# A change to a kernel

A Trainium2 kernel in Tile. Each change is traced through the code before it is run; then its result is given, and at the end why.

## The inputs

From the reference program:

~~~python
D_MODEL = 1024
BATCH = 1
SEQ = 1024
DEPTH = 1
DEC_BATCH = 1
DEC_SEQ = 32
PAST_LEN = 512
CHUNK = 64
N_HEADS = 16
HEAD_DIM = 64
ATTN_WIDTH = N_HEADS * HEAD_DIM
CONV_WIDTH = D_MODEL
CONV_K = 31
CONV_HIST = CONV_K - 1
Q_BLOCK = 128
EPS = 1e-6
OFF_Q = 0
OFF_K = OFF_Q + ATTN_WIDTH
OFF_V = OFF_K + ATTN_WIDTH
OFF_F = OFF_V + ATTN_WIDTH
OFF_GA = OFF_F + N_HEADS
OFF_UA = OFF_GA + ATTN_WIDTH
OFF_UB = OFF_UA + CONV_WIDTH
OFF_GB = OFF_UB + CONV_WIDTH
OFF_MA = OFF_GB + CONV_WIDTH
OFF_MB = OFF_MA + D_MODEL
IN_WIDTH = OFF_MB + D_MODEL
kernel_name = "fox_conformer_gated_hybrid_step"
_drawn_inputs = setup_inputs
def setup_inputs(seed: int = 0) -> dict:
    key = jax.random.key(seed)
    ks = jax.random.split(key, 20)
    nrm = lambda k, shape, scale: jax.random.normal(k, shape, jnp.float32) * scale
    return {
        "x_prompt": nrm(ks[0], (BATCH, SEQ, D_MODEL), 1.0),
        "x_sample": nrm(ks[1], (DEC_BATCH, DEC_SEQ, D_MODEL), 1.0),
        "cache_k": nrm(ks[2], (DEPTH, DEC_BATCH, PAST_LEN, N_HEADS, HEAD_DIM), 1.0),
        "cache_v": nrm(ks[3], (DEPTH, DEC_BATCH, PAST_LEN, N_HEADS, HEAD_DIM), 1.0),
        "cache_logf": jax.nn.log_sigmoid(nrm(ks[4], (DEPTH, DEC_BATCH, PAST_LEN, N_HEADS), 1.0) + 2.5),
        "state_conv": nrm(ks[5], (DEPTH, DEC_BATCH, CONV_HIST, CONV_WIDTH), 0.5),
        "norm_g": 1.0 + nrm(ks[6], (DEPTH, D_MODEL), 0.02),
        "w_in": nrm(ks[7], (DEPTH, D_MODEL, IN_WIDTH), D_MODEL ** -0.5),
        "b_f": jax.random.uniform(ks[8], (DEPTH, N_HEADS), jnp.float32, 1.0, 4.0),
        "q_g": 1.0 + nrm(ks[9], (DEPTH, HEAD_DIM), 0.02),
        "k_g": 1.0 + nrm(ks[10], (DEPTH, HEAD_DIM), 0.02),
        "w_dw": nrm(ks[11], (DEPTH, CONV_K, CONV_WIDTH), CONV_K ** -0.5),
        "b_dw": nrm(ks[12], (DEPTH, CONV_WIDTH), 0.02),
        "ln_g": 1.0 + nrm(ks[13], (DEPTH, CONV_WIDTH), 0.02),
        "ln_b": nrm(ks[14], (DEPTH, CONV_WIDTH), 0.02),
        "w_pa": nrm(ks[15], (DEPTH, ATTN_WIDTH, D_MODEL), ATTN_WIDTH ** -0.5),
        "w_pb": nrm(ks[16], (DEPTH, CONV_WIDTH, D_MODEL), CONV_WIDTH ** -0.5),
        "w_out": nrm(ks[17], (DEPTH, D_MODEL, D_MODEL), D_MODEL ** -0.5),
    }
def setup_inputs(seed=0):
    import zlib
    import numpy as np
    out = dict(_drawn_inputs(seed))
    spreads = {}
    factors = {'cache_logf': 6.42, 'q_g': 8.0, 'b_dw': 7.667, 'ln_g': 8.0, 'ln_b': 8.0}
    for name, (base, spread) in spreads.items():
        noise = np.random.default_rng([zlib.crc32(name.encode()), seed]).standard_normal(out[name].shape)
        drawn = base * np.exp(spread * noise) if base else spread * noise
        out[name] = __import__('jax').numpy.asarray(drawn.astype(out[name].dtype))
    for name, factor in factors.items():
        out[name] = (out[name] * factor).astype(out[name].dtype)
    return out
~~~

## The kernel

This version passes the check below. Parts that the changes do not touch are left out, as marked.

~~~python
from contextlib import ExitStack
import numpy as np
import concourse.bass as bass
import concourse.tile as tile
from concourse import mybir
F32 = mybir.dt.float32
F32R = mybir.dt.float32r
BF16 = mybir.dt.bfloat16
AF = mybir.ActivationFunctionType
ALU = mybir.AluOpType
AX = mybir.AxisListType
D = 1024
T = 1024
TS = 32
TT = T + TS
# ... lines 16 to 18 left out
KT = 8
# ... lines 20 to 24 left out
LNEXP = "natural_log_exp_and_others"
R_U, R_V, R_T, R_S = 0.3, 0.25, 0.3, 0.15
HB = 264
HT = 2 * HB
# ... lines 29 to 32 left out
VC = 260
GROUPS = ("ua", "ub", "ga", "ma", "k", "q", "gb", "mb")
OUTW = ("pb", "pa", "out")
WIDX = {(g, f): i * 8 + f for i, g in enumerate(GROUPS + OUTW) for f in range(8)}
V_NG, V_BDW, V_LNG, V_LNB, V_QG, V_KG, V_WDW, V_BF = 0, 8, 16, 24, 32, 33, 34, 282
# ... lines 38 to 42 left out
def build(tc, xT, xt, wv, wf, ckT, cv, clT, stT, vec, cst, yT, kT, vO, lfO, cpT, csT):
    nc = tc.nc
    es = ExitStack()
    PS = bass.MemoryType.PSUM
    def pool(name, bufs=1, stack=es, **kw):
        return stack.enter_context(tc.tile_pool(name=name, bufs=bufs, reuse_waits="tile", **kw))
# ... lines 49 to 56 left out
    s_g = {g: dram.tile([8, 128, TT], F32, name=f"s_{g}") for g in ("ma", "mb", "ga", "gb")}
# ... lines 58 to 61 left out
    cp = pool("cp")
# ... lines 63 to 65 left out
    rawp = []
    wps = []
    def f32(ap):
        return ap.bitcast(F32)
    def load_raw(key, offset=2000):
        with tc.high_priority(offset=offset):
            rawp.append(rawp.pop(0))
            raw = rawp[-1].tile([128, KT, 128], F32, name="raw", tag="raw", bufs=1)
            nc.sync.dma_start(raw, wf[WIDX[key]])
        return raw
    def split_w(raw, offset=2000):
        with tc.high_priority(offset=offset):
            wh = wps[0].tile([128, KT, 128], F32R, name="wh", tag="wh")
            nc.scalar.copy(wh, raw)
            wl = wps[0].tile([128, KT, 128], F32R, name="wl", tag="wl")
            for k0, k1 in WSP:
                nc.gpsimd.tensor_sub(wl[:, k0:k1, :], raw[:, k0:k1, :], f32(wh[:, k0:k1, :]))
        return wh, wl
    def mms(ps, w, rh, rl, sl, kts=range(KT), first=True, last=True):
        wh, wl = w
        n, N = 0, 3 * len(kts)
        for kt in kts:
            for a, b in ((wh, rh), (wl, rh), (wh, rl)):
                nc.tensor.matmul(ps, a[:, kt, :], b(kt, sl), start=(first and n == 0), stop=(last and n == N - 1))
# ... lines 90 to 93 left out
    chores = []
    pace = {"tick": 0, "n": 0, "rate": 0.0, "credit": 0.0}
    def later(n, fn):
        pace["n"] += 1
        late.append((pace["tick"] + n, pace["n"], fn))
        late.sort(key=lambda e: e[:2])
    def beat():
        pace["tick"] += 1
        while late and late[0][0] <= pace["tick"]:
            late.pop(0)[2]()
        if taps or chores:
            pace["credit"] += pace["rate"]
        while pace["credit"] >= 0 and (taps or chores):
            if chores:
                cost, fn = chores.pop(0)
                fn()
            else:
                cost = taps.pop(0)() or 1.0
            pace["credit"] -= cost
    plan = []
    split = {}
# ... lines 115 to 122 stand in the diff
        for c in range(3):
            ps = pspool.tile([128, CH], F32, name="pj", tag="pj")
            for kt in range(KT):
                mms(ps, w, rh, rl, csl(c), range(kt, kt + 1), kt == 0, kt == KT - 1)
                beat()
                if (c, kt) == (0, 5) and not split:
                    fetch()
                if kt < KT - 1:
                    yield False
            with tc.high_priority(offset=4000):
                evac(c, csl(c), ps)
            yield True
    def proj(*a):
        for _ in steps(*a):
            pass
    xp = pool("xp")
    xh = xp.tile([128, KT, TT], F32R, name="xh", tag="h")
    xl = xp.tile([128, KT, TT], F32R, name="xl", tag="l")
    X = lambda kt, sl: xh[:, kt, sl]
    XL = lambda kt, sl: xl[:, kt, sl]
    pps = ExitStack()
    pq = pool("pq", 1, stack=pps, space=PS)
    pjA = pool("pjA", 4, stack=pps, space=PS)
    class Banks:
        n = 0
        def tile(self, *a, **k):
            self.n += 1
            return (pq if self.n % 5 == 4 else pjA).tile(*a, **k)
    pj = Banks()
    st = pool("st", 2, stack=pps, space=PS)
    tr = pool("tr", 1, stack=pps, space=PS)
    pcv = ExitStack()
    cvp = pool("cvp", 2, stack=pcv, side="right")
    pwp = ExitStack()
    wps.append(pool("wp", 2, stack=pwp, side="right"))
    rawp.append(wps[0])
    us = {}
    taps = []
    pend = []
    def pump(n):
        for _ in range(min(n, len(taps))):
            taps.pop(0)()
    PCS = ((0, T, 0), (T + 30, TS, T))
# ... lines 166 to 172 stand in the diff
                pm = st.tile([128, 512], F32, name="psh", tag="st")
                for a, b in pieces(c * CH, CH):
                    o = slice(b.start - 30, b.stop - 30)
                    nc.tensor.matmul(pm[:, a], ones, y[:, o], start=True, stop=True)
                nc.scalar.mul(shift[:, csl(c)], pm[:, :CH], 1.0 / 128)
        nc.sync.dma_start(s_m, shift)
        sides["shift"] = shift
    def kept(f, y):
        nc.sync.dma_start(s_y[f, :, :T], y[:, :T])
        nc.sync.dma_start(s_y[f, :, T:], y[:, T + 30:])
    def from_shift(f, y):
        shift = sides["shift"]
        for o, n, a in PCS:
            nc.vector.tensor_sub(y[:, o:o + n], y[:, o:o + n], shift[:, a:a + n])
    def into_sums(f, y):
        for o, n, a in PCS:
# ... lines 189 to 202 left out
    def conv_taps(f):
        u = us.pop(f)
        def tap(i):
            w = vec_t[:, V_WDW + f * KC + i:V_WDW + f * KC + i + 1]
            if i == 0:
                y = sides["y", f] = cvp.tile([128, CW], F32, name="y", tag="y")
# ... lines 209 to 216 left out
        taps.extend(items[:4] + pend + items[4:])
# ... lines 218 to 222 left out
    def u_tile(f):
        while f > 1 and ("done", f - 2) not in sides:
            pump(1)
        u = us[f] = cvp.tile([128, UW], F32, name="u", tag="u")
# ... lines 227 to 234 left out
    def u_steps(f, pj):
        u = u_tile(f)
        def ev_ub(c, sl, ps):
            for a, b in pieces(c * CH, CH):
                nc.scalar.copy(u[:, b], ps[:, a])
# ... lines 240 to 245 left out
        for g, ev in (("ub", ev_ub), ("ua", ev_ua)):
            for _ in steps((g, f), X, XL, pj, ev):
                yield
        u_done(f)
    def u_proj(*a, **k):
        for _ in u_steps(*a, **k):
            pass
    xi = ExitStack()
    xip = pool("xip", 1, stack=xi, side="right")
    vec_t = cp.tile([128, NV], F32, name="vec_t")
# ... lines 256 to 261 left out
    order = ExitStack()
    E = mybir.EngineType
    order.enter_context(tc.manual_schedule(engines={E.PE, E.DVE, E.Activation}))
    raws = [xip.tile([128, KT, 128], F32, name="raw0", tag="raw0", bufs=2) for _ in range(2)]
    with tc.high_priority(offset=9000):
# ... lines 267 to 269 left out
        nc.sync.dma_start(raws[0], wf[WIDX["ub", 0]])
        nc.sync.dma_start(vec_t, vec)
        nc.sync.dma_start(raws[1], wf[WIDX["ua", 0]])
# ... lines 273 to 282 left out
    eps_t = cp.tile([128, 1], F32, name="eps_t")
    nc.vector.memset(eps_t, EPS)
    ident = cp.tile([128, 128], F32, name="ident")
    smask = cp.tile([128, TS], F32, name="smask")
    cmask = cp.tile([128, 128], F32, name="cmask")
    bones = cp.tile([128, 128], F32R, name="bones", tag="ob")
    qg8 = cp.tile([128, 1], F32, name="qg8")
    qs_t = cp.tile([128, 8, TS], F32, name="qs_t")
    ks_t = cp.tile([128, 8, TS], F32, name="ks_t")
    os_t = cp.tile([128, 8, TS], F32, name="os_t")
    rs9 = cp.tile([128, 9], F32, name="rs9")
    cq = cp.tile([128, 4], F32, name="cq")
    nc.vector.memset(rs9, 1.0)
    nc.scalar.preload_act_table_set(LNEXP)
# ... lines 297 to 300 left out
    half = slice(0, D // 2), slice(D // 2, D)
    rows = lambda t: min(128, TT - 128 * t)
    def squares(t, act=True, sl=slice(0, D), acc=None):
        r = rows(t)
        acc = rs9[:r, t:t + 1] if acc is None else acc
        sq = xip.tile([128, D], F32, name="sq", tag="sq", bufs=2)[:r, sl]
        x = xtok[t][:r, sl]
        if act:
            nc.scalar.activation(sq, x, AF.Square, accum_out=acc)
        else:
            nc.vector.scalar_tensor_tensor(sq, x, 1.0, x, op0=ALU.mult, op1=ALU.mult, accum_out=acc)
# ... lines 312 to 318 left out
    def scale(t, h, pool=False):
        r = rows(t)
        x, f = xtok[t][:r, half[h]], rs9[:r, t:t + 1]
# ... lines 322 to 326 left out
    def x_split(c, ws, u, jobs):
        o, n = XCH[c]
        sl = slice(o, o + n)
        pss = [pj.tile([128, 512], F32, name="pj", tag="pj") for _ in range(2)]
        def project(kt):
            for w, ps in zip(ws, pss):
                mms(ps[:, :n], w, X, XL, sl, range(kt, kt + 1), kt == 0, kt == KT - 1)
            if kt == KT - 1:
                for a, b in pieces(o, n):
                    nc.scalar.copy(u[:, b], pss[0][:, a])
# ... lines 337 to 342 left out
        for kt in range(KT):
            pt = tr.tile([128, 512], F32, name="ptx", tag="tr") if kt % 3 == 2 else st.tile([128, 512], F32, name="ptx", tag="st")
            for j in range((n + 127) // 128):
                r = min(128, n - 128 * j)
                nc.tensor.transpose(pt[:, 128 * j:128 * j + r],
                                    xtok[o // 128 + j][:r, 128 * kt:128 * kt + 128], ident[:r, :r])
            nc.scalar.mul(xh[:, kt, sl], pt[:, :n], vcol(V_NG, kt))
            nc.vector.scalar_tensor_tensor(xl[:, kt, sl], pt[:, :n], vcol(V_NG, kt), f32(xh[:, kt, sl]),
# ... lines 351 to 353 left out
            behind.append(lambda kt=kt: project(kt))
            if len(behind) > 2:
                behind.pop(0)()
# ... lines 357 to 359 left out
    ws0 = [[xip.tile([128, KT, 128], F32R, name=a, tag=a, bufs=2) for a in ("wh0", "wl0")] for _ in range(2)]
    def high(i, p):
        ks = slice(*WSP[p])
        nc.scalar.copy(ws0[i][0][:, ks, :], raws[i][:, ks, :])
    def low(i, p, eng):
        ks = slice(*WSP[p])
        eng.tensor_sub(ws0[i][1][:, ks, :], raws[i][:, ks, :], f32(ws0[i][0][:, ks, :]))
    part = cp.tile([128, 1], F32, name="part")
    squares(0)
    squares(1, sl=half[0])
    squares(1, False, half[1], part)
    nc.vector.tensor_add(rs9[:, 1:2], rs9[:, 1:2], part)
    step = root(0, 2)
    high(0, 0)
    step()
    scale(0, 0)
    scale(1, 0, True)
    scale(1, 1, True)
    scale(0, 1)
    high(1, 0)
    low(0, 0, nc.vector)
    steps_of = {}
    def rooted(t0, nt):
        steps_of[t0] = root(t0, nt)
    def consts():
        nc.vector.tensor_copy(smask, cst_t[:, C_SM:C_SM + TS])
# ... lines 386 to 392 stand in the diff
        1: [lambda: high(1, 1), lambda: low(1, 1, V), lambda: high(0, 2), lambda: low(0, 2, G)],
        2: [lambda: high(1, 2), lambda: low(1, 2, G), lambda: squares(2)],
        3: [lambda: squares(3), lambda: squares(4, False)],
        4: [lambda: rooted(2, 3)],
        5: [lambda: steps_of[2](), lambda: scale(2, 0), lambda: scale(3, 0, True), lambda: scale(4, 0)],
        6: [lambda: scale(3, 1, True), lambda: scale(2, 1)],
        7: [lambda: scale(4, 1)]})
    x_split(1, ws0, u0, {
        0: [lambda: squares(5), lambda: squares(6, False)],
        1: [lambda: squares(7)],
        2: [lambda: squares(8)],
        3: [lambda: rooted(5, 4)],
        4: [lambda: steps_of[5](), lambda: scale(5, 0), lambda: scale(6, 0, True)],
        5: [lambda: scale(7, 0), lambda: scale(8, 0), lambda: scale(6, 1, True)],
        6: [lambda: scale(5, 1), lambda: scale(7, 1)],
        7: [lambda: scale(8, 1)]})
    x_split(2, ws0, u0, {1: [fetch], 3: [consts], 5: [fetch]})
# ... lines 410 to 417 stand in the diff
    pvw = ExitStack()
    vp = pool("vp", 2, stack=pvw, side="right")
    xsm = vp.tile([128, KT, TS], F32, name="xsm", bufs=1)
    nc.vector.tensor_add(xsm, f32(xh[:, :, T:]), f32(xl[:, :, T:]))
    def split_v(c):
        wh2, wl2, raws2 = [], [], []
        for hf in range(2):
            with tc.high_priority(offset=1500):
                raw = vp.tile([128, 4, VC], F32, name="vraw", tag="vraw", bufs=2)
                nc.sync.dma_start(raw, wv[c, :, hf * 4:hf * 4 + 4, :])
                wh = vp.tile([128, 4, VC], F32R, name="vwh", tag="vwh", bufs=4)
                nc.scalar.copy(wh, raw)
                wl = vp.tile([128, 4, VC], F32R, name="vwl", tag="vwl", bufs=4)
                for k in (0, 2):
                    nc.gpsimd.tensor_sub(wl[:, k:k + 2, :], raw[:, k:k + 2, :], f32(wh[:, k:k + 2, :]))
            wh2.append(wh)
            wl2.append(wl)
            raws2.append(raw)
        def running():
            ps = pj.tile([128, 512], F32, name="pjs", tag="pj")
# ... lines 438 to 441 left out
            pace["credit"] -= 1.3
            later(4, lambda: gathered(ps))
        def gathered(ps):
            v4 = vp.tile([TS, 4, VC], F32, name="v4", tag="v4", bufs=1)
            for j in range(4):
                nc.scalar.copy(v4[:, j, :], ps[32 * j:32 * j + 32, :VC])
            vs = vp.tile([TS, VC], F32, name="vs", tag="vs", bufs=1)
# ... lines 449 to 452 left out
        later(14, running)
        return wh2, wl2
    pace["rate"] = R_U
    u_proj(1, pj)
    for c in range(4):
        if c == 2:
            while ("done", 0) not in sides:
# ... lines 460 to 463 left out
            later(6, shifted)
        pace["rate"] = R_V
        wh2, wl2 = split.pop(("v", c))
        for t in range(8):
            ps = pj.tile([128, 512], F32, name="pjv", tag="pj")
            n = 0
            for kt in range(KT):
                sl = slice(t * 128, t * 128 + 128)
                wh, wl = wh2[kt // 4][:, kt % 4, :], wl2[kt // 4][:, kt % 4, :]
                for a, b in ((xh[:, kt, sl], wh), (xl[:, kt, sl], wh), (xh[:, kt, sl], wl)):
# ... lines 474 to 476 left out
            if t == 2:
                fetch()
            vf = vp.tile([128, 256], F32, name="vf", tag="vf", bufs=6)
            nc.scalar.copy(vf, ps[:, :256])
            vb = vp.tile([128, 4, 128], F32R, name="vb", tag="vb", bufs=5)
            nc.scalar.copy(vb[:, :, 0:64], ps[:, :256].rearrange("p (h d) -> p h d", h=4))
            nc.scalar.copy(z[:, t, 4 * c:4 * c + 4], ps[:, 256:260])
            nc.sync.dma_start(vO[t * 128:t * 128 + 128, 256 * c:256 * c + 256], vf)
            def low(ps=ps, vb=vb, t=t, c=c):
                nc.vector.tensor_sub(vb[:, :, 64:128], ps[:, :256].rearrange("p (h d) -> p h d", h=4),
                                     f32(vb[:, :, 0:64]))
                nc.sync.dma_start(s_v[t, :, 4 * c:4 * c + 4, :], f32(vb))
            later(3, low)
    pvw.close()
    pst = ExitStack()
    pt = pool("pt", 1, stack=pst)
# ... lines 493 to 518 stand in the diff
        if e:
            pairs += [("ub", e, "ua", e)]
        if i == 5:
            pairs += [("gb", 4, "gb", 5)]
    pairs += [("gb", 6, "gb", 7)] + [("ga", f, "ga", f + 1) for f in range(0, 8, 2)]
    NP = len(pairs)
    BP = 56
    LEAD = 22
    W = {}
    S0 = [0]
    def at(t, fn):
        later(t - pace["tick"], fn)
    def raws_of(i):
        if i >= NP:
            return
        g, f, g2, f2 = pairs[i]
        with tc.high_priority(offset=2500):
            w = W[i] = {}
            for a, key in (("a", (g, f)), ("b", (g2, f2))):
                w[a] = pw.tile([128, KT, 128], F32, name="raw" + a, tag="raw" + a, bufs=2)
                nc.sync.dma_start(w[a], wf[WIDX[key]])
            w["a11"], w["a12"] = w["a"][:, 0:4, :], w["a"][:, 4:8, :]
            w["a21"], w["a22"] = w["b"][:, 0:4, :], w["b"][:, 4:8, :]
    def w_sum(i, dst, x, y, own=None):
        w = W[i]
        if own:
            w[dst] = pw.tile([128, 4, 128], F32, name=own, tag=own)
        else:
# ... lines 547 to 553 stand in the diff
            wl = pw.tile([128, 4, 128], F32R, name="swl", tag="swl", bufs=4)
            nc.gpsimd.tensor_sub(wl, raw, f32(wh))
        W[i][k] = wh, wl
    def prepare(i):
        if i >= NP:
            return
        s = S0[0] + i * BP
# ... lines 561 to 571 stand in the diff
    def x_block(k0, s):
        return tuple((lambda kt, c, a=a: a[:, k0 + kt, s.start + c * HB:s.start + c * HB + HB]) for a in (xh, xl))
# ... lines 574 to 613 stand in the diff
        return ap.rearrange("p (c n) -> p c n", c=2)
    def tile_t():
        return ev.tile([128, HT], F32, name="t", tag="t", bufs=3)
    def mul_u(u, half, a, b):
        if half:
            nc.vector.tensor_mul(u[:, 30 + HT:30 + T], a[:, :T - HT], b[:, :T - HT])
            nc.vector.tensor_mul(u[:, 60 + T:60 + T + TS], a[:, T - HT:], b[:, T - HT:])
        else:
            nc.vector.tensor_mul(u[:, 30:30 + HT], a, b)
    class Gates:
        def __init__(self, s, g, f, g2, f2):
            self.rows = (g, f), (g2, f2)
            self.fn = AF.Silu if g[0] == "g" else None
        def block(self, r, half, put):
            t = tile_t()
            put(t)
            g, f = self.rows[r]
            if self.fn is not None:
                nc.scalar.activation(t, t, self.fn)
            nc.sync.dma_start(s_g[g][f, :, HI if half else LO], t)
        def c11(self, b):
            t = tile_t()
            if self.fn is None:
                nc.scalar.copy(two(t), b)
            else:
                nc.scalar.activation(two(t), b, self.fn)
            g, f = self.rows[0]
            nc.sync.dma_start(s_g[g][f, :, LO], t)
    class Inputs:
# ... lines 643 to 645 left out
        def block(self, r, half, put):
            if not half:
                self.u = u = u_tile(self.f)
                put(u[:, 30:30 + HT])
                nc.vector.tensor_mul(u[:, 30:30 + HT], u[:, 30:30 + HT], self.sig)
                return
            t = tile_t()
            put(t)
            if r:
                self.ua = t
                return
            nc.scalar.activation(t, t, AF.Sigmoid)
            def end():
                mul_u(self.u, 1, self.ua, t)
                u_done(self.f)
            later(3, end)
        def c11(self, b):
            self.sig = tile_t()
            nc.scalar.activation(two(self.sig), b, AF.Sigmoid)
    class Keys:
# ... lines 666 to 668 left out
        def tile(self, r):
            if r not in self.n:
                self.n[r] = kqps[0].tile([128, TT], F32, name="qn", tag=f"qn{r}")
            return self.n[r]
        def block(self, r, half, put):
            sl = HI if half else LO
            put(self.tile(r)[:, sl])
            self.norm(r, half)
        def c11(self, b):
            nc.scalar.copy(two(self.tile(0)[:, LO]), b)
            self.norm(0, 0)
        def norm(self, r, half):
            f, qn = self.f, self.tile(r)
            gv, dst, smp = (qg8, s_q, qs_t) if r else (vec_t[:, V_KG:V_KG + 1], s_k, ks_t)
            sl = HI if half else LO
            o = sl.start
            n = T - HT if half else HT
# ... lines 686 to 691 stand in the diff
                nc.scalar.copy(s[1], s[2])
            def low():
                nc.vector.tensor_sub(s[0], s[2], f32(s[1]))
            def root():
                pm = bank()
                for c in range(2):
                    cs = slice(c * HB, c * HB + HB)
                    nc.tensor.matmul(pm[:, c, :HB], bones, s[1][:, cs], start=True, stop=False)
                    nc.tensor.matmul(pm[:, c, :HB], bones, s[0][:, cs], start=False, stop=True)
                s[2] = ri = kqps[0].tile([128, HT], F32, name="sf", tag="sf", bufs=1)
                nc.scalar.activation(two(ri), pm[:, :, :HB], AF.Ln, bias=eps_t, scale=1.0 / HD)
                nc.scalar.activation(ri, ri, AF.Exp, scale=-0.5)
            def scaled():
                nc.vector.scalar_tensor_tensor(qn[:, sl], qn[:, sl], gv, s[2], op0=ALU.mult, op1=ALU.mult)
            def out():
                nc.scalar.copy(s[1][:, :n], qn[:, o:o + n])
                nc.gpsimd.tensor_sub(s[0][:, :n], qn[:, o:o + n], f32(s[1][:, :n]))
                nc.sync.dma_start(dst[0, f * 128:(f + 1) * 128, o:o + n], f32(s[1][:, :n]))
                nc.sync.dma_start(dst[1, f * 128:(f + 1) * 128, o:o + n], f32(s[0][:, :n]))
                if not r:
                    nc.sync.dma_start(kT[f, :, sl], qn[:, sl])
                if half:
                    nc.gpsimd.tensor_scalar(smp[:, f, :], qn[:, T:TT], 1.0, 1.0, op0=ALU.mult, op1=ALU.mult)
            for d, fn in ((0, square), (3, low), (15 if (r, half) == (1, 1) else 22, root), (22 if (r, half) == (1, 1) else 28, scaled), (32, out)):
                at(t0 + d, fn)
    KIND = {"k": Keys, "ub": Inputs}
    def products(i):
        s = S0[0] + i * BP
        assert pace["tick"] == s
        prepare(i + 1)
        at(s + 34, lambda: raws_of(i + 2))
        p = KIND.get(pairs[i][0], Gates)(s, *pairs[i])
        ps = {}
        kept = {}
        def p1_out():
            kept["v"] = ev.tile([128, HT], F32, name="v", tag="v")
            nc.scalar.copy(two(kept["v"]), ps[0])
        def n2_out():
            kept["n"] = ev.tile([128, HT], F32, name="n", tag="n")
            nc.vector.tensor_sub(two(kept["n"]), ps[1], two(kept["v"]))
        def v3_out():
            nc.vector.tensor_add(two(kept["v"]), ps[2], two(kept["n"]))
        def c22(t):
            nc.vector.tensor_sub(two(t), two(kept["v"]), ps[3])
        def c21(t):
            nc.vector.tensor_add(two(t), ps[2], two(kept["n"]))
# ... lines 738 to 746 stand in the diff
                ps[b] = bank("ABCD"[b])[:, :, :HB]
            for c in range(2):
                for kt in range(4):
                    for n, (a, x) in enumerate(((wh, oh), (wl, oh), (wh, ol))):
                        nc.tensor.matmul(ps[b][:, c, :], a[:, kt, :], x(kt, c), start=(first and kt == 0 and n == 0),
                                         stop=(kt == 3 and n == 2), skip_group_check=not first)
                    beat()
        del W[i]
    NZ = 9 * H
    zf = z.rearrange("p a b -> p (a b)")
    def small(name):
        return fps[0].tile([128, NZ], F32, name=name, tag=name)
    def log_sigmoid():
        fps.append(pool("fp", 1, stack=pfp, side="right"))
        lf = fps[0].tile([128, 9, H], F32, name="lf")
        lff = lf.rearrange("p a b -> p (a b)")
        az, ee, s2, ac = small("az"), small("ee"), small("s2"), small("ac")
        V = nc.vector
        ops = [
# ... lines 766 to 771 left out
            lambda: V.tensor_mul(s2, ee, ee),
            lambda: V.tensor_scalar(ac, s2, 1.0 / 17, None, op0=ALU.mult),
        ]
        for m in range(7, 0, -1):
            ops.append(lambda m=m: V.scalar_tensor_tensor(ac, ac, 1.0 / (2 * m + 1), s2, op0=ALU.add, op1=ALU.mult))
# ... lines 777 to 782 left out
        chores.extend([(0.3, op) for op in ops])
        sides["lf"] = lf
    def forget_sums():
        lf = sides["lf"]
        lfT = fps[0].tile([H, TT], F32, name="lfT")
        def turned(c):
            pt = bank()[:, 0, :]
            for t in range(4 * c, min(4 * c + 4, 9)):
                r = 128 if t < 8 else TS
                nc.tensor.transpose(pt[:H, (t % 4) * 128:(t % 4) * 128 + r], lf[:r, t, :], ident[:r, :r])
            w = min(512, TT - c * 512)
            nc.vector.tensor_copy(lfT[:, c * 512:c * 512 + w], pt[:H, :w])
            if c == 2:
                forget_rows(lfT)
        for c in range(3):
            later(8 * c, lambda c=c: turned(c))
    def forget_rows(lfT):
# ... lines 800 to 817 left out
        def out():
            for i in range(2):
                nc.sync.dma_start(s_aq[:, i, :].rearrange("h (a n) -> h a n", n=128),
                                  mn.unsqueeze(1).broadcast_to([H, 8, 128]))
                nc.sync.dma_start(s_ak[:, 2 + i, :], f32(on16))
            for i, rw in enumerate((ch, cl)):
                nc.sync.dma_start(s_aq[:, 2 + i, :], f32(rw))
                nc.sync.dma_start(s_ak[:, i, :], f32(rw))
            for h in range(H):
                nc.sync.dma_start(cq[32 * (h % 4):32 * (h % 4) + 32, h // 4:h // 4 + 1],
                                  s_cs[h, PAST:].rearrange("(n o) -> n o", o=1))
        chores.extend(ops + [(0.0, out)])
    def to_keys():
        while chores:
            chores.pop(0)[1]()
        pfp.close()
        kqps.append(pool("kqp", 1, stack=pkq, side="right"))
    def tables_again():
# ... lines 836 to 846 stand in the diff
            nc.scalar.mul(two(mean[:, sl]), over_channels(mean, half), 1.0 / D)
        def spread(half):
            sl = HI if half else LO
            t = tile_t()
            nc.scalar.activation(t, mean[:, sl], AF.Square)
            pm = over_channels(rstd, half)
            nc.vector.scalar_tensor_tensor(two(rstd[:, sl]), pm, 1.0 / D, two(t), op0=ALU.mult, op1=ALU.subtract)
            nc.vector.tensor_scalar(rstd[:, sl], rstd[:, sl], EPS, None, op0=ALU.add)
        def root(half):
            sl = HI if half else LO
            v, y, w = rstd[:, sl], tile_t(), tile_t()
            nc.scalar.activation(y, v, AF.Ln)
            nc.scalar.activation(y, y, AF.Exp, scale=-0.5)
            nc.vector.tensor_copy(w, v)
            newton(v, w, y)
            nc.vector.tensor_add(mean[:, sl], mean[:, sl], shift[:, sl])
# ... lines 863 to 872 left out
            hs = slice(64 * h, 64 * h + 64)
            nc.sync.dma_start(f32(QB[0:64]), s_q[1, hs, :])
            nc.sync.dma_start(f32(QB[64:128]), s_q[0, hs, :])
            nc.sync.dma_start(f32(KB[0:64]), s_k[0, hs, :])
            nc.sync.dma_start(f32(KB[64:128]), s_k[1, hs, :])
            nc.sync.dma_start(f32(QA[0:64]), s_q[0, hs, :])
            nc.sync.dma_start(f32(QA[64:68]), s_aq[h])
            nc.sync.dma_start(f32(KA[0:64]), s_k[0, hs, :])
            nc.sync.dma_start(f32(KA[64:68]), s_ak[h])
            if h == 0:
                self.load_v()
        def load_v(self):
            h = self.h
            self.V = self.pool.tile([128, 8, 128], F32R, name="V", tag="V", bufs=1)
            nc.sync.dma_start(f32(self.V), s_v[:, :, h, :].rearrange("b t d -> t b d"))
    p2 = ExitStack()
# ... lines 889 to 903 stand in the diff
        print('taps left', len(taps))
        pump(len(taps))
    lns = s + (NP - 5) * BP
    at(lns + 18, ln_begin)
    for n, d in enumerate((36, 44, 80, 88, 94, 102)):
        at(lns + d, lambda n=n: ln[n]())
    def to_heads():
        pkq.close()
        pcv.close()
        hps.append(pool("hp0", 1, stack=p2, side="right"))
        heads[0].load()
        cps.append(pool("cpl", 2, stack=pcl, side="right"))
    def c_tile(f, t):
        b = {}
        def load():
            b["y"], b["g"] = y, g = [cps[0].tile([128, TT], F32, name=a, tag=a) for a in ("y3", "g3")]
            nc.sync.dma_start(y, s_y[f])
            nc.sync.dma_start(g, s_g["gb"][f])
        def norm():
            nc.vector.tensor_sub(b["y"], b["y"], mean)
            nc.vector.tensor_mul(b["y"], b["y"], rstd)
        def silu():
            nc.scalar.activation(b["y"], b["y"], AF.Silu, bias=vcol(V_LNB, f), scale=vcol(V_LNG, f))
        def out():
            nc.vector.tensor_mul(b["y"], b["y"], b["g"])
            nc.sync.dma_start(s_y[f], b["y"])
        for d, fn in ((0, load), (20, norm), (27, silu), (31, out)):
            at(t + d, fn)
# ... lines 932 to 938 stand in the diff
    while late:
        pace["tick"] += 1
        while late and late[0][0] <= pace["tick"]:
            late.pop(0)[2]()
    assert not taps and not chores
    tables_again()
    order.close()
    pcl.close()
    pst.close()
    es.enter_context(tc.manual_schedule(engines={E.PE}))
    wps[:] = [pool("wpB", 2)]
    rawp[:] = wps
    pq = pool("pq", 1, space=PS)
    sg = pool("sg")
    psS = pool("psS", 2, stack=p2, space=PS)
    psT = pool("psT", 3, stack=p2, space=PS)
    hps.append(pool("hp1", 1, stack=p2, side="right"))
    ap = pool("ap", 2, stack=p2, side="right")
    c_h = xp.tile([128, KT, TT], F32R, name="c_h", tag="h")
    c_l = xp.tile([128, KT, TT], F32R, name="c_l", tag="l")
    def c_half(f):
        c = ap.tile([128, TT], F32, name="c3", tag="c3")
        nc.sync.dma_start(c, s_y[f])
        nc.scalar.copy(c_h[:, f, :], c)
        nc.gpsimd.tensor_sub(c_l[:, f, :], c, f32(c_h[:, f, :]))
    def pb_steps(f):
        def ev(c, sl, ps):
# ... lines 966 to 971 left out
        return steps(("pb", f), lambda kt, sl: c_h[:, kt, sl], lambda kt, sl: c_l[:, kt, sl], pq, ev)
# ... lines 973 to 976 left out
    plan.extend(("pb", f) for f in range(1, 8))
    left = [8 * 24]
    def fill(n, whole=False):
        for _ in range(n):
# ... lines 981 to 983 left out
    class Sample:
# ... lines 985 to 1014 left out
        def turn(self):
# ... lines 1016 to 1020 left out
            pt = psT.tile([128, 512], F32, name="ptr2", tag="T")
            for b in range(4):
                nc.tensor.transpose(pt[:, 128 * b:128 * b + 128], pf[:, 128 * b:128 * b + 128], ident)
            nc.scalar.copy(pts[:, 0:4, :], pt.rearrange("p (b q) -> p b q", b=4))
            pt = psT.tile([128, 512], F32, name="ptr2", tag="T")
            nc.tensor.transpose(pt[:TS, :128], pf[:, PAST:], ident)
            nc.scalar.copy(pts[:TS, 4, :], pt[:TS, :128])
# ... lines 1028 to 1038 left out
    class Block:
# ... lines 1040 to 1064 left out
        def turn(self):
# ... lines 1066 to 1075 left out
            for u in range((i + 4) // 4):
                nj = min(4, i + 1 - 4 * u)
                pt = psT.tile([128, 512], F32, name="ptr2", tag="T")
                for j in range(nj):
                    nc.tensor.transpose(pt[:, 128 * j:128 * j + 128],
                                        P[:, 128 * (4 * u + j):128 * (4 * u + j) + 128], ident)
                p3 = pt[:, :128 * nj].rearrange("p (j q) -> p j q", j=nj)
                js = slice(4 * u, 4 * u + nj)
                nc.scalar.copy(pth[:, js, qo], p3)
                nc.vector.tensor_sub(ptl[:, js, qo], p3, f32(pth[:, js, qo]))
        def values(self):
# ... lines 1087 to 1099 left out
            nc.scalar.copy(ot[own, osl], po[oth, :256])
# ... lines 1101 to 1123 left out
    for n, b in enumerate(seq):
# ... lines 1125 to 1144 left out
    while left[0] > 24:
        fill(1)
    p2.close()
    p3 = ExitStack()
    pj3 = pool("pj3", 7, stack=p3, space=PS)
    pap = pool("pap", 1, stack=p3, side="right")
    ah = pap.tile([128, KT, TT], F32R, name="ah", tag="h")
    al = pap.tile([128, KT, TT], F32R, name="al", tag="l")
    class Banks3:
        n = 0
        def tile(self, *a, **k):
            self.n += 1
            return (pq if self.n % 8 == 0 else pj3).tile(*a, **k)
    pjC = Banks3()
    sg2 = pool("sg2", 4, stack=p3, side="right")
    bg = pool("bg", 5, stack=p3, side="right")
    rawp.extend(pool(f"rw{i}", 1, stack=p3, side="right") for i in range(2))
# ... lines 1162 to 1166 left out
    def a_half(f):
# ... lines 1168 to 1170 left out
        nc.scalar.copy(ah[:, f, :], a)
# ... lines 1172 to 1175 left out
    def outproj(g, rh, rl, mk):
        w = split_w(load_raw((g, 0)))
        pss = [pjC.tile([128, CH], F32, name="pj", tag="pj") for _ in range(3)]
        for kt in range(KT):
            for c in range(3):
                mms(pss[c], w, rh, rl, csl(c), range(kt, kt + 1), kt == 0, kt == KT - 1)
        ev = mk(0)
        with tc.high_priority(offset=4000):
            for c in range(3):
                ev(c, csl(c), pss[c])
        for f in range(1, 8):
            proj((g, f), rh, rl, pjC, mk(f))
    mh = xp.tile([128, KT, TT], F32R, name="mh", tag="h")
    ml = xp.tile([128, KT, TT], F32R, name="ml", tag="l")
    def mk_pa(f):
# ... lines 1191 to 1194 left out
        def ev(c, sl, ps):
            nc.vector.scalar_tensor_tensor(sma[:, sl], sma[:, sl], 1.0, ps, op0=ALU.add, op1=ALU.mult)
            nc.vector.scalar_tensor_tensor(sma[:, sl], yb[:, sl], 1.0, sma[:, sl], op0=ALU.mult, op1=ALU.add)
            nc.scalar.copy(mh[:, f, sl], sma[:, sl])
            nc.gpsimd.tensor_sub(ml[:, f, sl], sma[:, sl], f32(mh[:, f, sl]))
        return ev
    outproj("pa", lambda kt, sl: ah[:, kt, sl], lambda kt, sl: al[:, kt, sl], mk_pa)
    def mk_out(f):
        xres = big("xres")
        nc.sync.dma_start(xres, xT[:, f, :])
        def ev(c, sl, ps):
            nc.vector.scalar_tensor_tensor(xres[:, sl], ps, 0.5, xres[:, sl], op0=ALU.mult, op1=ALU.add)
            nc.sync.dma_start(yT[f, :, sl], xres[:, sl])
        return ev
    outproj("out", lambda kt, sl: mh[:, kt, sl], lambda kt, sl: ml[:, kt, sl], mk_out)
    p3.close()
    es.close()
# ... lines 1212 to 1215 left out
def layouts(x_prompt, x_sample, cache_k, cache_v, cache_logf, state_conv, norm_g, w_in, b_f, q_g, k_g,
# ... lines 1217 to 1222 left out
    W = a["w_in"][0]
    off = {"q": 0, "k": D, "v": 2 * D, "f": 3 * D, "ga": 3 * D + H, "ua": 4 * D + H, "ub": 5 * D + H,
           "gb": 6 * D + H, "ma": 7 * D + H, "mb": 8 * D + H}
    def tiles(w):
        return w.reshape(8, 128, 8, 128).transpose(2, 1, 0, 3)
    ws = [W[:, off[g]:off[g] + D] for g in GROUPS] + [a["w_pb"][0], a["w_pa"][0], a["w_out"][0]]
    wf = c(np.concatenate([tiles(w) for w in ws], axis=0))
    wvv = W[:, off["v"]:off["v"] + D].reshape(8, 128, 4, 256)
    wvf = W[:, off["f"]:off["f"] + H].reshape(8, 128, 4, 4)
# ... lines 1232 to 1253 left out
def unlayout(o):
# ... lines 1255 to 1259 left out
    cp = np.asarray(o["cpT"]).reshape(D, 30).T
    cs = np.asarray(o["csT"]).reshape(D, 30).T
    C = np.ascontiguousarray
    return (C(y[None, :T]), C(y[None, T:]),
            C(k[:T].reshape(1, 1, T, H, HD)), C(v[:T].reshape(1, 1, T, H, HD)), C(lf[:T].reshape(1, 1, T, H)),
            C(cp.reshape(1, 1, 30, D)),
# ... lines 1266 to 1279 left out
~~~

## The check

Each version is built for the chip and then run in the instruction-level simulator with its race detector on. The run must end, and the outputs must be finite and agree with the reference within bounds. A version can fail by a data race, a semaphore race, a deadlock, NaN or inf, wrong values, a read of memory that it has not written, or a refusal by the build. The simulator fills memory that was never written with NaN and refuses most reads of bytes that still belong to an earlier tile. Tile gives a tile its slot at its first write; tiles of one tag take their slots in the order in which the code first writes them, while other ready work may be reordered; a deadlock over slots is found when the kernel is built. The race detector takes semaphore waits and drains, with what follows from them, as order. Queue order serves between TensorE's matmuls and transposes, except in the row-tile case below; on another engine it does not order a compute instruction's write after an earlier compute instruction's read, whatever the distance. It also counts as data races, when nothing orders them, two engines on one PSUM bank and 32-partition quadrant, reads included; two matmuls from different row tiles of one tiling mode into one bank and quadrant; and two Pool instructions in which different Q7 cores both read or both write the same 16 partitions, the cores being counted from each operand's start partition. A wait on an engine's compute instruction covers its earlier compute instructions. Most reads of SBUF or PSUM bytes last written under another tensor's name are refused, padding included.

## Change 1, to the kernel above

~~~diff
--- before.py
+++ after.py
@@ -115,8 +115,6 @@
     def fetch():
         if plan:
             key = plan.pop(0)
-            if not plan:
-                rawp[:] = wps
             split[key] = split_v(key[1]) if key[0] == "v" else split_w(load_raw(key))
     def steps(key, rh, rl, pspool, evac):
         w = split.pop(key) if key in split else split_w(load_raw(key))
@@ -166,7 +164,7 @@
     sides = {}
     def shift_of(y):
         shift = cvp.tile([128, TT], F32, name="shift", bufs=1)
-        ones = cvp.tile([128, 128], F32, name="ones", bufs=1)
+        ones = vp.tile([128, 128], F32, name="ones", bufs=1)
         nc.gpsimd.memset(ones, 1.0)
         with tc.high_priority(offset=3000):
             for c in range(3):
@@ -386,7 +384,7 @@
         nc.vector.tensor_copy(cmask, cst_t[:, C_CM:C_CM + 128])
         nc.vector.tensor_copy(bones, cst_t[:, C_BO:C_BO + 128])
         nc.vector.tensor_scalar(qg8, vec_t[:, V_QG:V_QG + 1], 0.125, None, op0=ALU.mult)
-    plan.extend([("ub", 1), ("ua", 1)] + [("v", c) for c in range(4)] + [("ub", 2), ("ua", 2)])
+    plan.extend([("ub", 1), ("ua", 1)] + [("v", c) for c in range(4)] + [("ub", 2), ("ua", 2), ("ub", 3), ("ua", 3)])
     V, G = nc.vector, nc.gpsimd
     x_split(0, ws0, u0, {
         0: [lambda: low(1, 0, V), lambda: high(0, 1), lambda: low(0, 1, G)],
@@ -410,8 +408,6 @@
     for b in behind:
         b()
     xi.close()
-    prw = ExitStack()
-    rawp.extend(pool(f"rx{i}", 1, stack=prw, side="right") for i in range(2))
     u_done(0)
     z = cp.tile([128, 9, H], F32, name="z")
     nc.vector.memset(z, 0.0)
@@ -493,26 +489,33 @@
     pw = pool("pw", 1, stack=pst)
     ptm = ExitStack()
     tm = pool("tm", 1, stack=ptm, side="right")
-    t2 = [pt.tile([128, 4, HT], F32R, name=f"t2{a}") for a in "hl"]
-    t3 = [pt.tile([128, 4, HT], F32R, name=f"t3{a}") for a in "hl"]
+    t2, t3, t4 = [[pt.tile([128, 4, HT], F32R, name=n + a) for a in "hl"] for n in ("t2", "t3", "t4")]
     t1f = tm.tile([128, 4, HT], F32, name="t1f")
     LO, HI = slice(0, HT), slice(HT, TT)
-    def parts(dst, j, t, eng=None):
+    def parts(dst, j, t):
         nc.scalar.copy(dst[0][:, j, :], t)
-        (eng or nc.vector).tensor_sub(dst[1][:, j, :], t, f32(dst[0][:, j, :]))
+        nc.vector.tensor_sub(dst[1][:, j, :], t, f32(dst[0][:, j, :]))
     def t_build(j):
-        b11, b12, b22 = [tm.tile([128, HT], F32, name=a, tag=a, bufs=2) for a in ("b11", "b12", "b22")]
-        for b, k in ((b12, j), (b22, 4 + j)):
-            nc.gpsimd.tensor_add(b, f32(xh[:, k, HI]), f32(xl[:, k, HI]))
+        b11, b12, b22 = [tm.tile([128, HT], F32, name=a, tag=a) for a in ("b11", "b12", "b22")]
         t1 = t1f[:, j, :]
-        chores[:0] = [
-            (0.4, lambda: nc.vector.tensor_add(b11, f32(xh[:, j, LO]), f32(xl[:, j, LO]))),
-            (0.4, lambda: nc.vector.tensor_sub(t1, b11, b12)),
-            (0.4, lambda: nc.vector.tensor_sub(b12, b12, b22)),
-            (0.4, lambda: (parts(t3, j, b12), nc.vector.tensor_add(b22, b22, t1))),
-            (0.4, lambda: parts(t2, j, b22)),
-        ]
-    pairs = [("gb", 0, "gb", 1), ("ub", 3, "ua", 3), ("gb", 2, "gb", 3)]
+        def joined(b, k, s):
+            nc.gpsimd.tensor_add(b, f32(xh[:, k, s]), f32(xl[:, k, s]))
+        joined(b12, j, HI)
+        joined(b22, 4 + j, HI)
+        def lows():
+            joined(b11, 4 + j, LO)
+            nc.vector.tensor_sub(t3[1][:, j, :], b12, f32(t3[0][:, j, :]))
+        return [lambda: nc.vector.tensor_add(b11, f32(xh[:, j, LO]), f32(xl[:, j, LO])),
+                lambda: nc.vector.tensor_sub(t1, b11, b12),
+                lambda: (nc.vector.tensor_sub(b12, b12, b22), nc.scalar.copy(t3[0][:, j, :], b12)),
+                lambda: (nc.vector.tensor_add(b22, b22, t1), nc.scalar.copy(t2[0][:, j, :], b22)),
+                lows,
+                lambda: nc.vector.tensor_sub(t2[1][:, j, :], b22, f32(t2[0][:, j, :])),
+                lambda: (nc.vector.tensor_sub(b11, b11, b22), parts(t4, j, b11))]
+    def t_next(j):
+        if j < 4:
+            chores[:0] = [(0.6, fn) for fn in t_build(j)] + [(0.0, lambda: t_next(j + 1))]
+    pairs = [("gb", 0, "gb", 1), ("gb", 2, "gb", 3)]
     for i, e in enumerate((4, 5, 0, 6, 0, 7, 0, 0)):
         m = "ma" if i < 4 else "mb"
         pairs += [("k", i, "q", i), (m, 2 * i % 8, m, 2 * i % 8 + 1)]
@@ -547,7 +550,7 @@
             w[dst] = w[y]
         nc.vector.tensor_add(w[dst], w[x], w[y])
     def w_split(i, k):
-        raw = W[i][prods(i)[k][0]]
+        raw = W[i][PROD[k][0]]
         with tc.high_priority(offset=2000):
             wh = pw.tile([128, 4, 128], F32R, name="swh", tag="swh", bufs=4)
             nc.scalar.copy(wh, raw)
@@ -561,11 +564,9 @@
         at(s - 30, lambda: w_sum(i, "s1", "a21", "a22", "s1"))
         at(s - 27, lambda: w_sum(i, "s2", "s1", "a11", "s2"))
         at(s - 24, lambda: w_sum(i, "s3", "a11", "a21"))
-        at(s + (23 if i else 16), lambda: w_sum(i, "s4", "s2", "a12"))
+        at(s + 23, lambda: w_sum(i, "s4", "s2", "a12"))
         for k in range(7):
             at(s + 8 * k - LEAD, lambda k=k: w_split(i, k))
-    def prods(i):
-        return PROD if i else PROD[:5] + (PROD[6], PROD[5])
     PROD = (("a11", "b11", 0, True, True), ("s2", "t2", 1, True, True), ("s3", "t3", 2, True, True),
             ("s1", "t1", 3, True, True), ("a12", "b21", 0, False, True), ("a22", "t4", 2, False, True),
             ("s4", "b22", 3, False, True))
@@ -574,40 +575,27 @@
     OPS = {"b11": x_block(0, LO), "t1": x_block(0, HI), "b21": x_block(4, LO), "b22": x_block(4, HI)}
     def t_op(name, t):
         OPS[name] = tuple((lambda kt, c, a=a: a[:, kt, c * HB:c * HB + HB]) for a in t)
-    t_op("t2", t2)
-    t_op("t3", t3)
-    raws_of(0)
-    raws_of(1)
-    S0[0] = pace["tick"] + 6 * KT
+    for n, t in (("t2", t2), ("t3", t3), ("t4", t4)):
+        t_op(n, t)
+    S0[0] = pace["tick"] + 12 * KT
+    at(S0[0] - 60, lambda: (raws_of(0), raws_of(1)))
     prepare(0)
-    for j in range(4):
-        chores.append((0.0, lambda j=j: t_build(j)))
+    t_next(0)
     pace["rate"] = R_T
-    u_proj(2, pj)
-    assert pace["tick"] == S0[0]
-    while chores:
-        chores.pop(0)[1]()
+    for f in (2, 3):
+        u_proj(f, pj)
+    assert pace["tick"] == S0[0] and not chores
     t1 = (xh[:, 0:4, HI], xl[:, 0:4, HI])
     for j in range(4):
         parts(t1, j, t1f[:, j, :])
     ptm.close()
-    prw.close()
     pwp.close()
     pps.close()
-    pt4 = pool("pt4", 1, stack=pst)
     ev = pool("ev", 1, stack=pst)
     psW = pool("psW", 1, stack=pst, space=PS)
-    t4 = [pt4.tile([128, 4, HT], F32R, name=f"t4{a}") for a in "hl"]
-    t_op("t4", t4)
     pfp = ExitStack()
     pkq = ExitStack()
     fps, kqps = [], []
-    def t4_build(j):
-        b, c = [ev.tile([128, HT], F32, name="t", tag="t", bufs=3) for _ in range(2)]
-        nc.vector.tensor_add(b, f32(xh[:, 4 + j, LO]), f32(xl[:, 4 + j, LO]))
-        nc.vector.tensor_add(c, f32(t2[0][:, j, :]), f32(t2[1][:, j, :]))
-        nc.vector.tensor_sub(b, b, c)
-        parts(t4, j, b)
     def bank(tag="B"):
         return psW.tile([128, 2, 512], F32, name="ps" + tag, tag=tag)
     def two(ap):
@@ -686,6 +674,8 @@
             t0 = self.s + {(1, 1): 36, (0, 0): 62, (1, 0): 72, (0, 1): 82}[r, half]
             s = []
             def square():
+                if r and half:
+                    nc.scalar.preload_act_table_set(LNEXP)
                 s.extend(kqps[0].tile([128, HT], F32R, name=a, tag=a, bufs=3) for a in ("sa", "sb"))
                 s.append(kqps[0].tile([128, HT], F32, name="sf", tag="sf", bufs=1))
                 nc.scalar.activation(s[2], qn[:, sl], AF.Square)
@@ -738,9 +728,9 @@
         def c12(t):
             nc.vector.tensor_sub(two(t), ps[3], two(kept["n"]))
         for t, fn in ((9, p1_out), (18, n2_out), (26, v3_out), (34, lambda: p.block(1, 1, c22)),
-                      (42, lambda: p.c11(ps[0])), (50 if i else 58, lambda: p.block(1, 0, c21)), (58 if i else 50, lambda: p.block(0, 1, c12))):
+                      (42, lambda: p.c11(ps[0])), (50, lambda: p.block(1, 0, c21)), (58, lambda: p.block(0, 1, c12))):
             at(s + t, fn)
-        for k, (wn, xn, b, first, last) in enumerate(prods(i)):
+        for k, (wn, xn, b, first, last) in enumerate(PROD):
             wh, wl = W[i].pop(k)
             oh, ol = OPS[xn]
             if first:
@@ -836,11 +826,15 @@
         sides["tables"] = nc.scalar.preload_act_table_set("exp_and_others")
     def layernorm():
         shift = sides["shift"]
+        ones = []
         def over_channels(acc, half):
+            if not ones:
+                ones.append(cp.tile([128, 128], F32, name="ones_f", tag="ob"))
+                nc.vector.memset(ones[0], 1.0)
             pm = bank()[:, :, :HB]
             for c in range(2):
                 o = half * HT + c * HB
-                nc.tensor.matmul(pm[:, c, :], ones_f, acc[:, o:o + HB], start=True, stop=True)
+                nc.tensor.matmul(pm[:, c, :], ones[0], acc[:, o:o + HB], start=True, stop=True)
             return pm
         def means(half):
             sl = HI if half else LO
@@ -889,15 +883,11 @@
     pcl = ExitStack()
     hps, cps = [], []
     heads = [Head(h) for h in range(H)]
-    ones_f = cvp.tile([128, 128], F32, name="ones_f", tag="ones", bufs=1)
-    pace["rate"] = 0.0
-    for j in range(4):
-        later(4 + 7 * j, lambda j=j: t4_build(j))
     s = S0[0]
-    at(s + 32, lambda: pace.update(rate=R_S, credit=0.0))
-    at(s + 36, log_sigmoid)
-    at(s + BP + 36, forget_sums)
-    at(s + 3 * BP + 26, to_keys)
+    pace["rate"] = R_S
+    at(s + 2, log_sigmoid)
+    at(s + BP + 24, forget_sums)
+    at(s + 2 * BP + 26, to_keys)
     def ln_begin():
         taps.extend(pend)
         pend.clear()
@@ -932,7 +922,6 @@
     at(lns + 106, to_heads)
     for f in range(8):
         c_tile(f, lns + 108 + 20 * f)
-    nc.vector.memset(ones_f, 1.0)
     ln = layernorm()
     for i in range(NP):
         products(i)
~~~

### Trace

1. Hunks in order.
 - `fetch` drops `rawp[:] = wps`.
 - `ones` in `shift_of` moves from `cvp` to `vp`.
 - `plan` gains `("ub", 3), ("ua", 3)`.
 - The `prw`/`rx` pools go, leaving one `raw` slot in `wp`.
 - `t4` joins `pt`; `t_build` is rewritten with `b11`, `b12`, `b22` at one slot each; `t_next` chains the builds; `pairs` loses `("ub", 3, ...)`.
 - `prods(i)` becomes `PROD`; `s4` sits at `s + 23` for every pair.
 - `S0` is 12*KT ticks ahead, `raws_of` comes at `S0 - 60`, `u_proj` runs for 2 and 3, and `t4_build`/`pt4` go.
 - `square` gains `preload_act_table_set(LNEXP)`.
 - The out times are the same for all pairs.
 - `ones_f` moves to `cp`, tag "ob", which `bones` holds.
 - The times of `log_sigmoid`, `forget_sums` and `to_keys` change; the early memset of `ones_f` goes.

2. Plan and weight slots. `x_split(2)` fetches ub1 and ua1. In `u_proj(1)`, `steps` pops ub1 and, at (0,5), `split` still holds ua1, so nothing is fetched. During ua1 it fetches v0. The V loop fetches v1, v2, v3 and then ub2. `u_proj(2)` fetches ua2 and ub3; `u_proj(3)` fetches ua3 and then finds `plan` empty. `wh`/`wl` have two slots: the third tile, ub3, waits for ub2's matmuls, which are already issued. `raw` has one slot, freed by the previous split's ACT copy and Pool subtractions, also issued before. No cycle arises. After `pwp.close()`, `rawp` is reset by `rawp[:] = wps` before its next visible use.

3. Tick assertion. Each `steps` makes 3*8 = 24 beats; two keys times two features give 96, and 12*8 = 96. Chores: 4 builds of 7*0.6 = 4.2 give 16.8. Credit over 96 beats at `R_T` 0.3 is 28.8, less a deficit of one or two units. Chores are popped before taps, so `not chores` holds.

4. Does `t_build` still make the right operands? Trip j=0: b12 = X[0,HI] and b22 = X[4,HI] on Pool, b11 = X[0,LO] on DVE. t1 = b11 - b12; then b12 -= b22 gives t3, before b22 changes. b22 += t1 gives t2. `lows` refills b11 with X[4,LO] after t1 has read the old one, then takes t3's low part from b12. t2's low part reads b22, and b11 - b22 is X[4,LO] - t2, which is the old t4. j=3 uses X[3] and X[7] alike. Names are locals of each call, so no lambda binds late.

5. Can the single slots deadlock or race? At j=1 the Pool add into b12 needs `t3[1]`'s subtraction done, b22 needs b11 - b22 done, and b11 needs `parts(t4, ...)` done. The chain calls `t_next(1)` after all of these are issued, so every wait points backwards. The Pool refill of b11 follows a DVE read of the same tile, a dependence that Tile tracks. `parts(t1, ...)` overwrites xh HI only after all builds and both `u_proj` calls are issued.

6. A callback left from V: the last `later(3, low)` writes `vb` after `pvw.close()`, and `t_next(0)` now issues Pool writes into `tm` at once. Do they share bytes? `tm` takes 8448 + 3*2112 = 14784 bytes where `vp` began: small tiles, `vraw` (2*4160) and part of `vwh`, all with their last accesses issued. `vb` is made later in `vp`, further in. The build of `t3`, the first written tile of `pt`, is the third 0.6 chore, after about four beats at 0.3, while `low` fires at beat three. No reordered access follows.

7. Pair 0. `w_sum` s4 at s+23 overwrites a12, whose split (k=4) is at s+32-22 = s+10; s4's split (k=6) is at s+26. Raws come at s-60, before s1 at s-30 and the first split at s-22. `raws_of(2)` at s+34 reuses slot 0 after s+26. With `PROD` unpermuted, b=2 finishes with a22*t4 at s+48 and b=3 at s+56; c21 reads `ps[2]` at s+50 and c12 reads `ps[3]` at s+58. These agree.

8. `log_sigmoid` starts at s+2 with no credit reset, and `forget_sums` reads `lf` at s+80. There are at most about 21 ops at 0.3, or 6.3, with each left-out line counted as one. 78 beats at 0.15 give 11.7; a starting deficit of up to about 3 still leaves it done. `pfp` opens on the right after `tm` and `wp` close. `turned` takes bank B at pair offsets 24, 32 and 40; `ps[1]` is read at 18 and next allocated at 64, so it is free.

9. `to_keys` at s+138: the first Keys pair has index 2, s+112, and first uses `kqps` at +34 = s+146. Chores are drained before `pfp.close()`. The ops of `forget_rows` are left out; the drain runs whatever is queued. The table preload loads a set; the Trainium skill's ScalarE page says a load is placed before every activation that needs one, so a Silu between is served.

10. Does `ones_f` steal `bones`' bytes too soon? NP = 2+16+4+1+1+4 = 28, so lns = s+23*56 = s+1288. The last Keys pair has index 21, s+1176; its last `root` is at 82+22 = +104, s+1280. `ones_f` is first written at lns+36 = s+1324, after the last `bones` matmul; the slot wait orders the memset. It writes all 128x128 elements before its matmuls and serves both halves. At pair offset 36 bank B is free.

11. `ones` in `vp`: `later(6, shifted)` is queued at c == 2, and `vp` closes after c = 3, whose V tiles supply many beats. The memset covers the tile before its matmuls read it.

12. Space. In the `u_proj(2)` and `u_proj(3)` phase: +16896 for t4, -8192 for `rx`, -6336 for the b tiles, -512 for `ones`, so +1856 bytes. The V phase shrinks, and later phases lose 512 in `cvp`. Hidden tiles prevent a full total; the new phase comes close to the earlier Keys phase, which held t4, `ev` and `kqp` together. This stays the open risk.

13. No access lacks an order, and every new tile has its writer before its readers. The riskiest new access is `ones_f` over `bones`, closed by s+1280 before s+1324. The remaining doubt is SBUF room in the enlarged `pt` phase. The forecast is that the version passes.

Verdict before the run: it passes the check (chance of passing: 73 in 100).

### Result

The version passed the check.

## Why change 1 passed

A near version deadlocked:

~~~text
DeadlockException: Deadlock detected!
Tile u_3889 (needed by I-3890, InstMemset from kernel.py::225) is waiting for a slot of tag 'u' (without tag= or offset=, a tile's tag is its name) of pool 'cvp' (bufs=2); all of that tag's slots are held by u_2088, u_2332.
Tile rawa_2733 (needed by I-2734, InstDMACopy from kernel.py::542) is waiting for a slot of tag 'rawa' (without tag= or offset=, a tile's tag is its name) of pool 'pw' (bufs=2); all of that tag's slots are held by rawa_2267, rawa_2271.
[cut]
~~~

From that version to this one:

~~~diff
--- before.py
+++ after.py
@@ -827,11 +827,13 @@
     def layernorm():
         shift = sides["shift"]
-        ones_f = cp.tile([128, 128], F32, name="ones_f", tag="ob")
-        nc.vector.memset(ones_f, 1.0)
+        ones = []
         def over_channels(acc, half):
+            if not ones:
+                ones.append(cp.tile([128, 128], F32, name="ones_f", tag="ob"))
+                nc.vector.memset(ones[0], 1.0)
             pm = bank()[:, :, :HB]
             for c in range(2):
                 o = half * HT + c * HB
-                nc.tensor.matmul(pm[:, c, :], ones_f, acc[:, o:o + HB], start=True, stop=True)
+                nc.tensor.matmul(pm[:, c, :], ones[0], acc[:, o:o + HB], start=True, stop=True)
             return pm
         def means(half):
~~~

The weakest place is `ones_f`, which now shares tag "ob" of the single-slot pool `cp` with `bones`. Its slot is free only when every reader of `bones` is done, and `Keys.norm.root` issues those matmuls inside `products`.

In the passing code the memset stands in `over_channels` behind `if not ones:`. The first call comes from the `ln` callbacks, no earlier than lns+36 = s+1324. The last `bones` matmul is issued at s+1176+82+22 = s+1280, so the slot wait points only to earlier work.

The near version wrote `nc.vector.memset(ones_f, 1.0)` on entry to `layernorm()`, and `ln = layernorm()` runs before `products(i)`. `manual_schedule` names `E.DVE`, so that memset stood in the Vector order ahead of all Vector work in the products. It waited for matmuls whose inputs need that work.

The part of the message that is printed does not name `ones_f`; the rest is cut. It names waits that are likely consequences: `rawa_2733` waits for slots read by `w_sum` on Vector, and `u_3889` for slots held by two earlier `u` tiles, whose last readers stand on lines left out. The two versions differ only in where `ones_f` is made and filled. The rule, slot at first write and release after all accessors, comes from the stated Tile behaviour and the code.

On a chip. No chip run of this version is shown, and a pass in the simulator leaves that open.

The trace in hindsight. Step 10 decided it. Recounted: 28 pairs, last Keys pair 21, 1176+104 = 1280, 1288+36 = 1324. It asked only whether bytes were taken "too soon"; the near run shows the danger as a deadlock, which the same order closes.



Step 8's "about 21 ops" and step 9's `forget_rows` rest on left-out lines. So does step 10's first `ln` callback. Step 6's place for `vb`, "further in", is a guess about layout. The result settles the space doubt of step 12 (its net of +1856 bytes recounts) and the tick assertion of step 3.

To carry over. When a tile is moved onto a tag whose single slot an older tile holds, check that its first write is issued after the older tile's last reader, above all on an engine kept in manual order.
